# A change to a kernel

A Trainium2 kernel in raw Bass. Each change is traced through the code before it is run; then its result is given, and at the end why.

## The inputs

From the reference program:

~~~python
D_MODEL = 1024
BATCH = 1
SEQ = 512
DEPTH = 2
GRID_W = 64
CTX_LEN = 256
N_MIXERS = 3
CHUNK = 64
CONV_K = 3
Q_BLOCK = 128
ROPE_BASE = 10000.0
EPS = 1e-6
ADA_CHUNKS = 6
GDN_HEADS = 8
GDN_HEAD_K = 128
GDN_HEAD_V = 128
GDN_KW = GDN_HEADS * GDN_HEAD_K
GDN_VW = GDN_HEADS * GDN_HEAD_V
GDN_IN = 2 * GDN_KW + 2 * GDN_VW + 4 * GDN_HEADS
SSD_INNER = 2 * D_MODEL
SSD_HEAD_DIM = 64
SSD_HEADS = SSD_INNER // SSD_HEAD_DIM
SSD_GROUPS = 8
SSD_STATE = 128
SSD_GN = SSD_GROUPS * SSD_STATE
SSD_CONV_CH = SSD_INNER + 2 * SSD_GN
SSD_IN = SSD_INNER + SSD_CONV_CH + 2 * SSD_HEADS
MLA_HEADS = 16
MLA_NOPE = 64
MLA_ROPE = 32
MLA_V = 64
MLA_Q_RANK = 768
MLA_KV_RANK = 256
MLA_IN = MLA_Q_RANK + MLA_KV_RANK + MLA_ROPE
N_EXPERTS = 16
EXPERT_FF = 1024
EC_CAPACITY = 2
F32 = jnp.float32
FOX_HEADS = 8
FOX_HEAD_DIM = 64
FOX_WIDTH = FOX_HEADS * FOX_HEAD_DIM
POOL_WINDOWS = (2, 4, 8, 16)
POOL_GROUPS = len(POOL_WINDOWS)
POOL_WIDTH = D_MODEL - FOX_WIDTH
LRU_WIDTH = D_MODEL
def setup_inputs(seed=0):
    out = dict(first_inputs(seed))
    for name, value in second_inputs(seed + 1).items():
        if name != "x":
            out[name + "_2"] = value
    return out
def setup_inputs(seed=0):
    import zlib
    import numpy as np
    out = dict(_drawn_inputs(seed))
    spreads = {}
    factors = {'gdn_norm_g': 2.979,
     'ssd_conv_b': 3.357,
     'ssd_d': 3.058,
     'od_b_a_2': 58.953,
     'od_b_x_2': 25.003,
     'norm2_g': 2.932}
    for name, (base, spread) in spreads.items():
        noise = np.random.default_rng([zlib.crc32(name.encode()), seed]).standard_normal(out[name].shape)
        drawn = base * np.exp(spread * noise) if base else spread * noise
        out[name] = __import__('jax').numpy.asarray(drawn.astype(out[name].dtype))
    for name, factor in factors.items():
        out[name] = (out[name] * factor).astype(out[name].dtype)
    return out
~~~

## The kernel

This version passes the check below. Parts that the changes do not touch are left out, as marked.

~~~python
from contextlib import ExitStack, contextmanager
import numpy as np
import concourse.bass as bass
from concourse import mybir
F32 = mybir.dt.float32
U32 = mybir.dt.uint32
ALU = mybir.AluOpType
ACT = mybir.ActivationFunctionType
AX = mybir.AxisListType
P = 128
D = 1024
KT = D // P
HALF_K = KT // 2
NX, NC = 512, 256
T = NX + NC
TC, TX = NC // P, NX // P
TT = TC + TX
EPS = 1e-6
SLOT = 4096
GH, GK = 8, 128
SH, SP_, SG, SN = 32, 64, 8, 128
# ... lines 22 to 24 left out
CAPX, CAPC = 2 * NX // NE, 2 * NC // NE
CAP = CAPX + CAPC
FH, FD = 8, 64
# ... lines 28 to 31 left out
FWD, BWD = 0, 1
GROUP = 32
# ... lines 34 to 47 left out
class Ring:
# ... lines 49 to 55 left out
        self.slot, self.before, self.times, self.turn = [], [], [], []
        self.last, self.count, self.turns, self.wide, self.next = {}, {}, {}, 0, 0
# ... lines 58 to 74 left out
        self.last[slot] = n
    def place(self, slot):
        return self.buf[:, slot, :] if slot < self.slots else self.extra[:, slot - self.slots, :]
    def part(self, slot, shape):
        flat = self.place(slot)[:, 0:int(np.prod(shape[1:]))]
        return flat.rearrange("p (a b) -> p a b", b=shape[2]) if len(shape) == 3 else flat
    def parts(self, n):
# ... lines 82 to 84 left out
        _, a, b = sources[0].shape
# ... lines 86 to 92 left out
        _, a, b = sources[0].shape
# ... lines 94 to 117 left out
class Core:
    def __init__(self, nc, ctx, dram):
        self.nc, self.ctx, self.dram = nc, ctx, dram
        self.bank = [ctx.enter_context(nc.psum_tensor(f"bank{i}", [P, 512], F32)) for i in range(8)]
        self.stages, self.buffers = 0, 0
    def sb(self, ctx, name, *shape):
        self.buffers += 1
        return ctx.enter_context(self.nc.sbuf_tensor(f"{name}_b{self.buffers}", [P, *shape], F32))
# ... lines 126 to 140 left out
def flat_rows(ap):
    names = " ".join("abcdef"[:len(ap.shape)])
    flat = ap.rearrange(f"{names} -> ({names})") if len(ap.shape) > 1 else ap
    return flat.rearrange("(r p) -> r p", p=P)
def constants(core):
    nc, ctx, dram = core.nc, core.ctx, core.dram
    core.ident = core.sb(ctx, "ident", P)
    core.ones = core.sb(ctx, "ones", P)
    core.tri = core.sb(ctx, "tri", 2, P)
    core.strict = core.sb(ctx, "strict", 2, P)
    core.level = core.sb(ctx, "level", len(LEVELS), P)
    core.iota = core.sb(ctx, "iota", 2 * CAPX)
    core.zero = core.sb(ctx, "zero", 1)
    core.eps = core.sb(ctx, "eps", 1)
    pieces, at = {}, 0
    for name, _ in VECTORS:
# ... lines 157 to 160 left out
    core.cols = core.sb(ctx, "cols", groups * P)
    core.col0 = {name: first for name, (first, _) in pieces.items()}
    width = {n: int(np.prod(dram[n].shape)) for n in HEADED}
    heads = core.sb(ctx, "heads", sum(width.values()))
    core.head, first = {}, 0
    for n in HEADED:
        core.head[n] = heads[:, first:first + width[n]]
        first += width[n]
    core.c2 = core.sb(ctx, "c2", KT, 2)
# ... lines 170 to 177 left out
    with ExitStack() as own:
        rows = core.sb(own, "vector_rows", groups, P)
        with core.stage("rows_loaded", "rows_blank", "made", "turned", "copied") as (
# ... lines 181 to 232 left out
            def _(pe):
                pe.wait_ge(made, 3)
                pe.wait_ge(rows_loaded, 16 * (len(copies) + len(HEADED)))
                for g in range(groups):
                    last = pe.transpose(core.bank[0][:, g * P:(g + 1) * P], rows[:, g, :], core.ident[:])
                last.then_inc(turned, 1)
            @block.scalar
            def _(act):
                act.wait_ge(copied, 1)
                for i, name in enumerate(("c", "c_ctx")):
                    first = core.col0[name]
                    act.activation(core.c2[:, :, i], core.cols[:, first:first + KT], ACT.Silu)
def columns(core, name, index=0, count=KT):
# ... lines 246 to 249 left out
def ada_multiply(core, pe, bank, name):
    w = core.ring.view(name)
    for k in range(KT):
        group = slice(GROUP * (k % TILES), GROUP * (k % TILES) + GROUP)
        last = pe.matmul(bank[group, :], core.c32[:, k, :], w[:, k, :], start=(k < TILES), stop=(k >= KT - TILES))
# ... lines 255 to 257 left out
        last = pe.matmul(target[:, 2 * c:2 * c + 2], rows[:, c * P:(c + 1) * P], core.ada_pick[:], start=True, stop=True)
    return last
def ada_bias(core, layer, first, last):
    at = core.col0["ada_b"] + 48 * layer
    return core.cols[:, at + first:at + last].unsqueeze(2).to_broadcast([P, last - first, 2])
def ada_factor(core, dve, layer, n):
    norm, chunk = (("norm1_g", 1), ("norm2_g", 4))[n]
    g = columns(core, norm, layer).unsqueeze(2).to_broadcast([P, KT, 2])
# ... lines 266 to 268 left out
def ada(core, X):
    mod = core.mods[0]
    with ExitStack() as own, core.stage("moved", "m", "turned", "laid") as (block, moved, m, turned, laid):
# ... lines 272 to 294 left out
        def _(dve):
# ... lines 296 to 298 left out
            dve.tensor_reduce(core.ada_pick[:], core.ident[:].rearrange("p (q i) -> p i q", i=GROUP)[:, 0:2, :], AX.X,
# ... lines 300 to 309 left out
class Renorm:
    POST = ("post_squared", "post_mean", "post_rooted", "post_inverse", "gained", "joined")
    PRE = ("squared", "mean", "rooted", "inverse", "scaled_on_scalar", "scaled_on_vector", "turned",
           "moved_on_scalar", "moved_on_vector")
    def __init__(self, core, own, sems, groups, X, ready, bank, junk, xn=None, hT=None, factor=None, shift=None, M=None,
# ... lines 315 to 317 left out
        self.core, self.groups, self.X, self.M, self.gain, self.residual = core, groups, X, M, gain, residual
        self.ready, self.bank, self.junk, self.xn, self.hT = ready, bank, junk, xn, hT
        self.factor, self.shift, self.scalar_rows, self.free = factor, shift, scalar_rows, free
        n = sum(len(g) for g in groups)
        self.ss, self.rms, self.inv = (core.sb(own, x, n) for x in ("sum_squares", "rms", "inverse_rms"))
# ... lines 323 to 328 left out
    def numbers(self, g):
        return slice(self.first(g), self.first(g + 1))
    def rows(self, g):
        return [(q, self.first(g) + q, t) for q, t in enumerate(self.groups[g])]
# ... lines 333 to 336 left out
    def square(self, act, source, sums, n, sem):
        if self.junked:
            act.wait_ge(*self.junked)
        act.activation(self.junk, source, ACT.Square, accum_out=sums[:, n:n + 1]).then_inc(sem, 1)
# ... lines 341 to 345 left out
    def post_root(self, act, g):
        c = self.numbers(g)
        act.wait_ge(self.sem["post_mean"], g + 1)
        act.activation(self.post_rms[:, c], self.post_ss[:, c], ACT.Sqrt).then_inc(self.sem["post_rooted"], 1)
# ... lines 350 to 353 left out
    def post_inverse(self, dve, g):
# ... lines 355 to 363 left out
        dve.reciprocal(self.post_inv[:, c], self.post_rms[:, c]).then_inc(self.sem["post_inverse"], 1)
# ... lines 365 to 379 left out
    def pre_square(self, act, g):
        for q, n, t in self.rows(g):
            self.wait_joined(act, g, q)
            self.square(act, self.X(t), self.ss, n, self.sem["squared"])
    def pre_root(self, act, g):
        c = self.numbers(g)
        act.wait_ge(self.sem["mean"], g + 1)
        act.activation(self.rms[:, c], self.ss[:, c], ACT.Sqrt).then_inc(self.sem["rooted"], 1)
    def pre_inverse(self, dve, g):
        c = self.numbers(g)
        dve.wait_ge(self.sem["squared"], c.stop)
        dve.tensor_scalar(self.ss[:, c], self.ss[:, c], 1.0 / D, EPS, ALU.mult, ALU.add) \
            .then_inc(self.sem["mean"], 1)
        dve.wait_ge(self.sem["rooted"], g + 1)
        dve.reciprocal(self.inv[:, c], self.rms[:, c]).then_inc(self.sem["inverse"], 1)
# ... lines 395 to 415 left out
    def turn(self, pe, g, after=None):
        for q, n, t in self.rows(g):
# ... lines 418 to 421 left out
            for i in range(2):
                for k in range(4):
                    c = (4 * i + k) * P
                    last = pe.transpose(self.bank(g, q, i)[:, k * P:(k + 1) * P], self.xn(g, q, t)[:, c:c + P],
                                        self.core.ident[:])
                last.then_inc(self.sem["turned"], 1)
    def move_on_scalar(self, act, g):
        for q, n, t in self.rows(g):
            act.wait_ge(self.sem["turned"], 2 * n + 1)
            for k in range(4):
                source, target = self.bank(g, q, 0)[:, k * P:(k + 1) * P], self.hT(t)[:, k, :]
                f = self.factor(t)[:, k:k + 1]
                if self.shift:
                    last = act.activation(target, source, ACT.Identity, scale=f, bias=self.shift(t)[:, k:k + 1])
# ... lines 436 to 438 left out
    def move_on_vector(self, dve, g):
        for q, n, t in self.rows(g):
# ... lines 441 to 447 left out
            else:
                last = dve.tensor_tensor(self.hT(t)[:, 4:8, :], bank[:].rearrange("p (k c) -> p k c", c=P),
                                         self.factor(t)[:, 4:8].unsqueeze(2).to_broadcast([P, 4, P]), ALU.mult)
            last.then_inc(self.sem["moved_on_vector"], 1)
def norm_rows(core, X, groups, sources, hT, factor, shift, xn, last_load, gain_source=None, loaded_before=None):
# ... lines 453 to 504 left out
CV = T + 2
HALF_T = T // 2
SEQ0 = NC + 2
def chunk_cols(t):
    return t * P + (0 if t < TC else 2)
CONV_ORDER = (1, 2, 4, 6, 7, 5, 3)
# ... lines 511 to 516 stand in the diff
        firsts = products = combined = 0
        for u, (_, _, _, kind, _) in enumerate(units):
            parts = [("tile", 0, h) for h in range(2)] + [("tile", 1, h) for h in range(2)]
            if kind == "late":
                parts = [("late", side, 0) for side in range(2)]
# ... lines 522 to 530 stand in the diff
                    products += 1
                self.place[u, part] = (len(self.slots), products)
                self.slots.append((u, part))
            self.made.append((firsts, combined))
            if self.seven(u):
                firsts += 1
# ... lines 537 to 544 left out
        return max(n for (v, _), (_, n) in self.place.items() if v == u)
# ... lines 546 to 552 left out
def conv_project(core, hT, units, taps, bias, last_load, token_blocks, S, side=(), complete=False, skip=None, chain=None, claim=None):
    nc = core.nc
    with ExitStack() as own, core.stage("product", "token_sums", "weight_sums", "first_copied", "combined", "padded",
                                        "blank", "convolved", "activated", "squared", "summed", "rooted", "inverted",
# ... lines 557 to 560 left out
            squared, summed, rooted, inverted, spread, turned, stored, normed, side_done, side_copied, side_turned,
            side_moved, side_added, *chain_sems):
        decays = DecayChain(core, own, *chain) if chain else None
        if decays:
            decays.begin(chain_sems)
        kinds = [unit[3] for unit in units]
# ... lines 567 to 574 stand in the diff
        N = len(units)
        table = ConvTable(units, len(side))
# ... lines 577 to 586 stand in the diff
            return 2 * sum(not table.seven(v) for v in range(u)) + tile + 1
        def post_bank(side, h):
            return core.bank[4 + 2 * side + h]
        def acc(u, part, n):
            return core.bank[table.bank(u, part)][:, 0:n]
        def weights(u):
            name, c, _, _, _ = units[u]
            w = core.ring.view(name)
            a, b = slice(c * P, (c + 1) * P), slice((c + 1) * P, (c + 2) * P)
            return w[:, 0:HALF_K, a], w[:, HALF_K:KT, a], w[:, 0:HALF_K, b], w[:, HALF_K:KT, b]
        def halves_of(r, first_half):
            if first_half:
                return ((r[:, 1:1 + NC], 0, NC), (r[:, SEQ0 + 1:SEQ0 + 1 + HALF_T - NC], NC, HALF_T))
            return ((r[:, SEQ0 + 1 + HALF_T - NC:CV + 1], 0, HALF_T),)
# ... lines 601 to 606 left out
        def _(pool):
            pool.memset(raw[:, :, 0:1], 0.0)
            pool.memset(raw[:, :, NC + 1:NC + 3], 0.0)
            pool.memset(raw[:, :, CV + 1:CV + 2], 0.0).then_inc(blank, 1)
        @block.tensor
        def _(pe):
# ... lines 613 to 625 left out
            def side_product(j):
                if j < len(side):
                    load = "ada{}_{}".format(*side[j])
                    core.ring.wait(pe, load)
                    u = j // 2
                    wait_bank(u, ("side", j, 0))
                    ada_multiply(core, pe, core.bank[table.bank(u, ("side", j, 0))], load).then_inc(side_done, 1)
            def side_turn(j):
                if j < len(side):
                    pe.wait_ge(side_copied, j + 1)
                    ada_turn(core, pe, core.bank[table.bank(j // 2, ("side", j, 0))][:, 0:8], side_rows[:, j % 2, :]) \
                        .then_inc(side_turned, 1)
# ... lines 638 to 665 left out
            def turn(u, tile):
                if u < 0 or kinds[u] != "turn":
                    return
                n = tiles_before(u, "turn") + tile
                pe.wait_ge(activated, 2 * u + tile + 1)
                wait_post_banks(u, tile)
                for h, (a, b) in enumerate(turn_runs):
                    for t in range(a, b):
                        last = pe.transpose(post_bank(tile, h)[:, (t - a) * P:(t - a + 1) * P],
                                            cv[:, tile, chunk_cols(t):chunk_cols(t) + P], core.ident[:])
                last.then_inc(turned, 1)
            def wait_post_banks(u, tile):
                if tiles_before(u, "turn"):
# ... lines 679 to 715 stand in the diff
            if decays:
                decays.multiply(pe, hT)
            for u, (name, _, _, kind, _) in enumerate(units):
                if u == 0 or units[u - 1][0] != name:
                    core.ring.wait(pe, name)
                side_product(2 * u)
# ... lines 722 to 727 left out
                elif u == 0:
                    plain(u, 0, 0)
                    plain(u, 0, 1)
                    side_turn(2 * u)
                    side_product(2 * u + 1)
                    if decays:
                        decays.turn(pe)
                    plain(u, 1, 0)
                    plain(u, 1, 1)
                    side_turn(2 * u + 1)
                else:
# ... lines 739 to 745 stand in the diff
                    if decays and u == 1:
# ... lines 747 to 758 stand in the diff
                    posts(u - 1, 2)
            for place in range(3):
                posts(N - 1, place)
        @block.scalar
        def _(act):
            def copy_side(j):
                if j < len(side):
                    act.wait_ge(side_done, j + 1)
                    act.sem_inc(core.ring.used_up("ada{}_{}".format(*side[j])), 1)
                    if j >= 2:
                        act.wait_ge(side_turned, j - 1)
                    act.activation(side_rows[:, j % 2, :], core.bank[table.bank(j // 2, ("side", j, 0))][:],
                                   ACT.Copy).then_inc(side_copied, 1)
            def move_side(j):
                if j < len(side):
                    layer, n = side[j]
                    act.wait_ge(side_turned, j + 1)
                    act.activation(core.mods[layer][:, 4 * n:4 * n + 4, :].rearrange("p c i -> p (c i)"),
                                   core.bank[table.bank(j // 2, ("side", j, 0))][:, 0:8], ACT.Copy).then_inc(side_moved, 1)
            def lay(u, tile):
# ... lines 779 to 781 left out
                if kinds[u] == "late":
# ... lines 783 to 794 left out
            def silu(u, tile):
                _, _, ch, kind, target = units[u]
                cols = late_cols if kind == "late" else slice(0, CV)
                act.wait_ge(convolved, 3 * (2 * u + tile + 1))
                out = target[tile] if kind in ("plain", "late") else cv[:, tile, cols]
                act.activation(out, cv[:, tile, cols], ACT.Silu,
                               bias=bias(ch + tile) if bias else 0.0).then_inc(activated, 1)
            def root(u):
# ... lines 803 to 812 stand in the diff
                if table.seven(u):
                    part = ("product", 1, 0)
                    act.wait_ge(product, table.product(u, part))
                    if table.seven(u - 1):
                        act.wait_ge(combined, table.combined(u - 1, "u2"))
                    act.activation(first[:], acc(u, part, HALF_T), ACT.Copy).then_inc(first_copied, 1)
                elif u == 0:
                    lay(0, 0)
                if u:
                    silu(u - 1, 0)
# ... lines 823 to 836 stand in the diff
                    if kinds[u] == "late":
                        lay(u, 1)
                    root(u - 1)
            silu(N - 1, 0)
            silu(N - 1, 1)
            root(N - 1)
        @block.vector
        def _(dve):
# ... lines 845 to 902 left out
            def convolve(u, tile):
                _, _, ch, kind, _ = units[u]
                n = 2 * u + tile
                lo, hi = (SEQ0, SEQ0 + NX) if kind == "late" else (0, CV)
# ... lines 907 to 911 left out
                if u:
                    dve.wait_ge(activated, n - 1)
                    if kinds[u - 1] == "turn":
                        dve.wait_ge(turned, tiles_before(u - 1, "turn") + tile + 1)
                    elif kinds[u - 1] == "unit":
                        dve.wait_ge(normed, tiles_before(u - 1, "unit") + tile + 1)
# ... lines 918 to 922 left out
                dve.scalar_tensor_tensor(out=y, in0=r[:, lo + 2:hi + 2], scalar=taps(2, ch + tile), in1=y, op0=ALU.mult,
                                         op1=ALU.add).then_inc(convolved, 1)
            def square(u, tile):
                if u < 0 or kinds[u] != "unit":
                    return
# ... lines 928 to 934 stand in the diff
                    return
                n = tiles_before(u, "unit")
# ... lines 937 to 954 stand in the diff
                    return
                dve.wait_ge(turned, tiles_before(u, "turn") + tile + 1)
                for h, (a, b) in enumerate(turn_runs):
                    view = post_bank(tile, h)[:, 0:(b - a) * P]
                    if skip:
# ... lines 960 to 1017 left out
class Narrow:
    def __init__(self, core, own, n, tokens, banks):
        self.core, self.n = core, n
        self.lane = 32 if n <= 32 else 64
        self.tiles = P // self.lane
        self.runs = [(i * (tokens // len(banks)), (i + 1) * (tokens // len(banks))) for i in range(len(banks))]
        self.banks = [core.bank[b] for b in banks]
        self.pad = core.sb(own, "narrow_weight", KT, self.lane)
        self.pick = core.sb(own, "narrow_pick", n)
        self.parts = core.sb(own, "narrow_parts", tokens)
    def lay(self, dve, laid):
        if self.n < self.lane:
            dve.memset(self.pad[:], 0.0).then_inc(laid, 1)
        dve.tensor_reduce(self.pick[:], self.core.ident[:].rearrange("p (q i) -> p i q", i=self.lane)[:, 0:self.n, :],
                          AX.X, ALU.add).then_inc(laid, 1)
    def fill(self, dve, laid, w):
        if self.n < self.lane:
            dve.wait_ge(laid, 2)
            dve.tensor_copy(self.pad[:, :, 0:self.n], w).then_inc(laid, 1)
    def ready(self, pe, laid):
        pe.wait_ge(laid, 3 if self.n < self.lane else 1)
    def multiply(self, pe, w, hT, multiplied):
        weight = self.pad if self.n < self.lane else w
        for (a, b), bank in zip(self.runs, self.banks):
            for k in range(KT):
                lane = slice(self.lane * (k % self.tiles), self.lane * (k % self.tiles + 1))
                last = pe.matmul(bank[lane, 0:b - a], weight[:, k, :], hT[:, k, a:b], start=(k < self.tiles),
                                 stop=(k >= KT - self.tiles))
            last.then_inc(multiplied, 1)
    def copy(self, dve, multiplied, copied):
        for r, ((a, b), bank) in enumerate(zip(self.runs, self.banks)):
            dve.wait_ge(multiplied, r + 1)
            dve.tensor_copy(self.parts[:, a:b], bank[:, 0:b - a]).then_inc(copied, 1)
    def turn(self, pe, acc, copied):
        for r, (a, b) in enumerate(self.runs):
            pe.wait_ge(copied, r + 1)
            for t in range(a // P, b // P):
                last = pe.matmul(acc[:, t, :], self.parts[:, t * P:(t + 1) * P], self.pick[:], start=True, stop=True)
# ... lines 1056 to 1065 left out
class DecayChain:
    NAMES = ("narrow_laid", "narrow_multiplied", "narrow_copied", "narrow_turned", "decay_on_vector",
             "decay_on_scalar", "decay_summed")
    def __init__(self, core, own, load, H, bias, a_log, dec, with_beta):
        n = 2 * H
        self.core, self.load, self.H, self.n, self.bias, self.a_log, self.dec = core, load, H, n, bias, a_log, dec
# ... lines 1072 to 1078 left out
        self.sums = core.bank[6][:, 0:TT * n].rearrange("p (t d h) -> p t d h", d=2, h=H)
        self.wholes = core.bank[7][:, 0:TT * n].rearrange("p (t n) -> p t n", n=n)
    def begin(self, sems):
        (self.laid, self.multiplied, self.copied, self.turned, self.on_vector, self.on_scalar, self.summed) = sems
    def flat(self, v):
        return v[:].rearrange("p t d h -> p t (d h)")
    def multiply(self, pe, hT):
        self.core.ring.wait(pe, self.load)
        self.narrow.ready(pe, self.laid)
        self.narrow.multiply(pe, self.core.ring.view(self.load), hT, self.multiplied)
    def turn(self, pe):
# ... lines 1090 to 1101 stand in the diff
            pe.wait_ge(self.on_scalar, 4)
    def wait_last_banks(self, pe):
        pe.wait_ge(self.on_vector, 7)
        pe.wait_ge(self.on_scalar, 5 if self.with_beta else 4)
    def fill(self, dve):
        self.narrow.lay(dve, self.laid)
# ... lines 1108 to 1111 left out
    def gates(self, dve):
        x, ax, done = self.x, self.ax, self.on_vector
        dve.wait_ge(self.turned, 1)
        dve.tensor_tensor(x[:], self.acc[:, :, self.first:], self.bias.unsqueeze(1).to_broadcast([P, TT, self.n]),
# ... lines 1116 to 1121 left out
        step = self.flat(self.dec.step)
        dve.tensor_tensor(step, x[:], self.ex[:], ALU.add).then_inc(done, 1)
        dve.wait_ge(done, 4)
        dve.scalar_tensor_tensor(out=self.flat(self.dec.g), in0=step, scalar=-1.0,
                                 in1=self.a[:].unsqueeze(1).to_broadcast([P, TT, self.n]), op0=ALU.mult,
                                 op1=ALU.mult).then_inc(done, 1)
    def differences(self, dve):
        dve.wait_ge(self.summed, 1)
        dve.tensor_copy(self.dec.cum[:], self.sums).then_inc(self.on_vector, 1)
        dve.wait_ge(self.on_vector, 6)
        dve.tensor_tensor(self.ex[:], self.wholes, self.flat(self.dec.cum), ALU.subtract).then_inc(self.on_vector, 1)
    def steps_to_end(self, dve):
        if not self.with_beta:
            dve.wait_ge(self.on_scalar, 4)
            dve.tensor_tensor(self.dec.to_end[:], self.dec.to_end[:], self.dec.step[:], ALU.mult)
    def softplus(self, act):
# ... lines 1138 to 1141 left out
        act.activation(self.ex[:], self.ex[:], ACT.Ln, bias=self.core.ones[:, 0:1]).then_inc(self.on_scalar, 1)
        if self.with_beta:
            act.activation(self.flat(self.dec.beta), self.acc[:, :, 0:self.n], ACT.Sigmoid).then_inc(self.on_scalar, 1)
    def exponentials(self, act):
        act.wait_ge(self.on_vector, 7)
        act.activation(self.dec.from_start[:], self.dec.cum[:], ACT.Exp)
        act.activation(self.flat(self.dec.to_end), self.ex[:], ACT.Exp)
        act.activation(self.flat(self.dec.whole), self.wholes, ACT.Exp).then_inc(self.on_scalar, 1)
GQ = 4
def delta_scan(core, qT, kT, V, O, dec, h0, last_load):
# ... lines 1152 to 1162 left out
    SMALL, TOP = LEVELS[:-1], LEVELS[-1]
    POM = ["a1", "a2", "attn"] + [f"a{s}" for s in SMALL[2:]]
    halves = (slice(0, TOP), slice(TOP, P))
# ... lines 1166 to 1169 left out
    with ExitStack() as own, core.stage("pe_f", "pe_b", "dve_f", "dve_b", "act_f", "act_b", "pool_f", "pool_b",
# ... lines 1171 to 1189 left out
        unit = core.sb(own, "d_unit", TOP)
# ... lines 1191 to 1202 left out
        flat = "p h c -> p (h c)"
        def wide(x, d, t):
            return x[:, t, d, h0:h0 + GQ].unsqueeze(2).to_broadcast([P, GQ, P])
        def over_heads(m):
            return m.unsqueeze(1).to_broadcast([P, GQ, P])
        def over_small(m):
            return m.unsqueeze(1).to_broadcast([P, GQ, TOP])
# ... lines 1210 to 1238 left out
        def _(pool):
            def attention(s):
                for d in (FWD, BWD):
# ... lines 1242 to 1244 left out
                    pool.tensor_tensor(AT[:, d], G[:, d], over_heads(core.tri[:, d, :]), ALU.mult) \
                        .then_inc(pom[d].sem, 1)
            for s in steps():
                for n, size in enumerate(SMALL):
# ... lines 1249 to 1264 left out
        def _(pe):
# ... lines 1266 to 1274 left out
            def turned(d, s, size):
                if size == TOP:
                    for h in range(GQ):
                        last = pe.transpose(B[d][3][:, h, :], U[:, d, h, :], core.ident[:])
                else:
                    for pair in range(GQ // 2):
                        both = slice(2 * pair, 2 * pair + 2)
                        last = pe.transpose(small_bank(d, 3)[:, both, :].rearrange("p h c -> p (h c)"),
                                            UW[:, d, 0, both, :].rearrange("p h c -> p (h c)"), core.ident[:])
# ... lines 1284 to 1295 left out
            def first_sums():
                for d in (FWD, BWD):
                    t = ORDER[d][0]
                    for h in range(GQ):
                        last = pe.matmul(B[d][0][:, h, :], dec.g[:, t, d, h0 + h:h0 + h + 1].to_broadcast([P, P]),
                                         core.tri[:, d, :], start=True, stop=True)
                    last.then_inc(first_rows[d], 1)
            def gram(d, s):
                if not own_gram(d, s):
                    return
                cols = slice(chunk_cols(ORDER[d][s]), chunk_cols(ORDER[d][s]) + P)
# ... lines 1307 to 1310 left out
            pe.transpose(B[BWD][3][0:ROWS, 0, :], dec.cum[:].rearrange("p t d h -> p (t d h)"), core.ident[:]) \
# ... lines 1312 to 1314 left out
            for s in steps():
                for d in (FWD, BWD):
                    cols = slice(chunk_cols(ORDER[d][s]), chunk_cols(ORDER[d][s]) + P)
# ... lines 1318 to 1320 left out
                for d in (FWD, BWD):
                    cols = slice(chunk_cols(ORDER[d][s]), chunk_cols(ORDER[d][s]) + P)
# ... lines 1323 to 1326 left out
                    for h in range(GQ):
                        last = pe.transpose(B[d][0][:, h, :], kT[:, h, cols], core.ident[:])
# ... lines 1329 to 1335 left out
                for d in (FWD, BWD):
# ... lines 1337 to 1341 left out
                    for h in range(GQ):
                        for rows in halves:
                            last = pe.matmul(small_bank(d, 1)[rows, h, :], A[rows, d, 0, h, :], unit[rows, :],
                                             start=True, stop=True)
                    last.then_inc(pem[d].sem, 1)
                for n, size in enumerate(LEVELS):
# ... lines 1348 to 1395 left out
        def _(act):
            for s in steps():
                for d in (FWD, BWD):
# ... lines 1399 to 1407 left out
                    for h in range(GQ):
                        last = act.activation(G[:, d, h, :], rows[:, h, :], ACT.Abs, scale=-1.0,
                                              bias=dec.cum[:, t, d, h0 + h:h0 + h + 1])
# ... lines 1411 to 1447 left out
        def _(dve):
            def beside(d, s, size):
# ... lines 1450 to 1465 left out
                elif size == 8:
                    wait(dve, dvm[d], s, "rest")
                    dve.tensor_tensor(R[:, d], R[:, d], wide(dec.beta, d, t), ALU.mult).then_inc(dvm[d].sem, 1)
# ... lines 1469 to 1504 left out
            for s in steps():
# ... lines 1506 to 1542 left out
                for d in (FWD, BWD):
# ... lines 1544 to 1550 left out
                    dve.tensor_tensor(S[:, d], S[:, d], wide(dec.whole, d, t), ALU.mult).then_inc(dvm[d].sem, 1)
# ... lines 1552 to 1563 left out
def gemm_seven(core, src, groups, tiles, evac, last_load, T, on_scalar=False, tail=None, heads=None):
# ... lines 1565 to 1573 left out
    with ExitStack() as own, core.stage("token_sums", "weight_sums", "plain", "product", "combined", "first_copied",
# ... lines 1575 to 1593 left out
        def sums(i):
# ... lines 1595 to 1732 left out
        def _(dve):
# ... lines 1734 to 1743 left out
            def add_third(i):
# ... lines 1745 to 1747 left out
                dve.tensor_tensor(sums(i)[2], A11, A21, ALU.subtract).then_inc(token_sums, 1)
# ... lines 1749 to 1824 left out
    def __init__(self, core, own, X, M, gain_source, hT=None, factor=None, out=None):
        self.core, self.X, self.M, self.gain_source, self.hT = core, X, M, gain_source, hT
# ... lines 1827 to 1853 left out
        self.core, self.X, self.source, self.first, self.xn, self.hT, self.junk = core, X, source, first, xn, hT, junk
# ... lines 1855 to 1899 left out
        self.core, self.y, self.yT, self.gate, self.streams, self.first = core, y, yT, gate, streams, first
# ... lines 1901 to 1905 left out
        self.tiles, self.cols, self.moved, self.combined = tiles, cols, moved, combined
# ... lines 1907 to 1946 left out
class DeltaHeads(Heads):
# ... lines 1948 to 1953 left out
    def start_scalar(self, act, part):
        count = TT * GH // 2
        for n in range(part * count, part * count + count):
            if n:
                act.wait_ge(self.squared, n)
            t, h = n // GH, n % GH
            act.activation(self.junk[:], self.y[:, t, h * GK:(h + 1) * GK], ACT.Square,
                           accum_out=self.ss[:, n:n + 1]).then_inc(self.squared, 1)
    def on_scalar(self, act, v):
        if v == 0:
            act.wait_ge(self.mean, 1)
            act.activation(self.rms[:], self.ss[:], ACT.Sqrt).then_inc(self.rooted, 1)
    def on_vector(self, dve, v):
        if v == 0:
            dve.wait_ge(self.squared, TT * GH)
            dve.tensor_scalar(self.ss[:], self.ss[:], 1.0 / GK, EPS, ALU.mult, ALU.add).then_inc(self.mean, 1)
            dve.wait_ge(self.rooted, 1)
            dve.reciprocal(self.inv[:], self.rms[:]).then_inc(self.inverse, 1)
# ... lines 1972 to 1980 left out
    def move_on_scalar(self, act, v, side, banks, rows=(0, 1)):
# ... lines 1982 to 1986 left out
    def move_on_vector(self, dve, v, side, banks, rows=(0, 1)):
# ... lines 1988 to 1997 left out
class BlockHeads(Heads):
    def __init__(self, core, own, kept, y, yT, gate):
        super().__init__(core, own, y, yT, gate, 1, TC)
        self.parts = core.sb(own, "row_squares", TX, SI // 512)
# ... lines 2002 to 2006 left out
    def on_scalar(self, act, v):
        j = self.cols[v]
        for q, n, t in self.rows(v):
            act.wait_ge(self.gated, n + 1)
            if n:
                act.wait_ge(self.squared, n)
            act.activation(self.junk[:], self.y[:, t, j * 512:(j + 1) * 512], ACT.Square,
                           accum_out=self.parts[:, t, j:j + 1]).then_inc(self.squared, 1)
# ... lines 2015 to 2022 left out
    def move_on_scalar(self, act, v, side, banks, rows=(0, 1)):
# ... lines 2024 to 2030 left out
    def move_on_vector(self, dve, v, side, banks, rows=(0, 1)):
# ... lines 2032 to 2037 left out
    def end_scalar(self, act):
        act.wait_ge(self.mean, 2)
        act.activation(self.rms[:], self.rms[:], ACT.Sqrt).then_inc(self.rooted, 1)
    def end_vector(self, dve):
        dve.wait_ge(self.squared, 2 * len(self.tiles))
        dve.tensor_reduce(self.rms[:], self.parts[:], AX.X, ALU.add).then_inc(self.mean, 1)
        dve.wait_ge(self.mean, 1)
        dve.tensor_scalar(self.rms[:], self.rms[:], 1.0 / SI, EPS, ALU.mult, ALU.add).then_inc(self.mean, 1)
        dve.wait_ge(self.rooted, 1)
        dve.reciprocal(self.inv, self.rms[:]).then_inc(self.inverse, 1)
def add_scaled(X, gate, inv, tmp):
    def evac(dve, linked, j, r, t, part):
        cols = slice(j * 512, (j + 1) * 512)
# ... lines 2051 to 2056 left out
        cols = slice(j * width, (j + 1) * width)
# ... lines 2058 to 2191 left out
def even_project(core, hT, QT, KT_, U, V, uT, nlf, last_load):
    groups, lead = len(WINDOWS), WINDOWS[-1]
    with ExitStack() as own, core.stage("projected", "moved", "made", "summed", "mixed", "counted", "gate_on_vector",
# ... lines 2195 to 2215 left out
        def _(pe):
# ... lines 2217 to 2234 left out
            for g in range(groups):
                pe.wait_ge(moved, 2 * EVEN_BANKS + g + 1)
                pe.wait_ge(summed, g + 1)
                pe.matmul(core.bank[g][:], w[:, g, :], pooled[:, g, :], start=True, stop=True).then_inc(mixed, 1)
        @block.scalar
        def _(act):
            for n, (name, c, target) in enumerate(jobs):
# ... lines 2242 to 2246 left out
                if n == 12:
# ... lines 2248 to 2250 left out
                    act.activation(fa[:], fa[:], ACT.Ln, bias=core.ones[:, 0:1]).then_inc(gate_on_scalar, 1)
        @block.vector
        def _(dve):
# ... lines 2254 to 2265 left out
            for g, window in enumerate(WINDOWS):
# ... lines 2267 to 2275 left out
                dve.tensor_tensor(pooled[:, g, :], pooled[:, g, :], U[:, g, lead:], ALU.subtract) \
                    .then_inc(summed, 1)
            narrow.copy(dve, multiplied, copied)
            dve.sem_inc(core.ring.used_up("ev_f"), 1)
            bias = core.head["ev_b_f_2"].unsqueeze(1).to_broadcast([P, TX, FH])
            dve.wait_ge(gate_turned, 1)
            dve.tensor_tensor(fx[:], facc, bias, ALU.add).then_inc(gate_on_vector, 1)
# ... lines 2283 to 2296 left out
def forgetting_attention(core, QT, KT_, V, nlf, aT, last_load):
    pairs, parts = FH // 2, NX // FD
    units = [(p, s) for p in range(pairs) for s in range(parts)]
    DEPTH = 3
    with ExitStack() as own, core.stage("crow", "laid", "scored", "added", "maxed", "exped", "inverted", "normed",
# ... lines 2302 to 2327 left out
        def _(pe):
# ... lines 2329 to 2345 left out
            def values(p):
                pe.wait_ge(moved, parts * (p + 1))
# ... lines 2348 to 2397 left out
        def _(dve):
            def norm(u):
                b, w = u % DEPTH, width(u)
                dve.wait_ge(exped, u + 1)
                dve.reciprocal(ri[:, b:b + 1], sm[:, b:b + 1]).then_inc(inverted, 1)
                dve.wait_ge(inverted, u + 1)
# ... lines 2404 to 2428 left out
def odd_mix(core, hT, raw, xr, gate, y, last_load):
    tiles = LD // P
    taps = core.col0["od_conv_w_2"]
    with ExitStack() as own, core.stage("projected", "moved", "blank", "convolved", "softened", "soft_made", "gates",
# ... lines 2433 to 2481 left out
        def _(act):
# ... lines 2483 to 2493 left out
            act.activation(soft[:, 0, :], soft[:, 0, :], ACT.Ln, bias=core.ones[:, 0:1]).then_inc(soft_made, 1)
            for n in range(KT):
                move(n)
            for k in range(KT):
# ... lines 2498 to 2503 left out
                act.activation(r[:, b, :], core.bank[4 + 2 * b][:], ACT.Sigmoid,
                               bias=columns(core, "od_b_a_2")[:, k:k + 1]).then_inc(opened, 1)
                act.activation(i[:, b, :], core.bank[4 + 2 * b + 1][:], ACT.Sigmoid,
                               bias=columns(core, "od_b_x_2")[:, k:k + 1]).then_inc(opened, 1)
# ... lines 2508 to 2512 left out
                act.wait_ge(squared, k + 1)
                act.activation(th[:, b, :], th[:, b, :], ACT.Sqrt).then_inc(rooted, 1)
            move(2 * KT - 1)
        @block.vector
        def _(dve):
# ... lines 2518 to 2532 left out
            for k in range(KT):
                bias = columns(core, "od_conv_b_2")[:, k:k + 1]
# ... lines 2535 to 2549 left out
            for k in range(KT):
# ... lines 2551 to 2559 left out
                dve.scalar_tensor_tensor(out=TH, in0=TH, scalar=-2.0, in1=DE, op0=ALU.mult,
                                         op1=ALU.mult).then_inc(squared, 1)
                dve.wait_ge(rooted, k + 1)
# ... lines 2563 to 2691 left out
def expert_order():
    order = []
# ... lines 2694 to 2875 left out
def ssd_scan(core, BT, CT, XS, Y, dec, g0, last_load):
    PE_BACK, POOL_BACK, DVE_OUT = ["bturn", "state"], ["te", "fade"], ["within", "scaled", "out"]
    ACT_FRONT, DVE_FRONT = ["gap", "decay"], ["cbm", "w"]
    with ExitStack() as own, core.stage(
# ... lines 2880 to 2907 left out
        bank = [[core.bank[4 * d + i] for i in range(4)] for d in (FWD, BWD)]
# ... lines 2909 to 2945 left out
        def _(pe):
# ... lines 2947 to 2957 left out
            for u, (s, g) in enumerate(units):
                f = u - first
                for d in (FWD, BWD):
# ... lines 2961 to 2965 left out
                    pe.transpose(bank[d][1][:, 0:P], BT[:, g, cols], core.ident[:]).then_inc(peb[d].sem, 1)
# ... lines 2967 to 2992 left out
        def _(act):
            act.wait_ge(rows_turned, 1)
            act.activation(turned[:].rearrange("p n c -> p (n c)"), bank[FWD][0][:, 0:2 * P], ACT.Copy).then_inc(rows_copied, 1)
            for u in range(len(units)):
# ... lines 2997 to 3004 left out
                for d in (FWD, BWD):
# ... lines 3006 to 3009 left out
                    for r in range(SR):
                        last = act.activation(E[:, d, f % 2, r, :], RW[:, d, f % 2, r, :], ACT.Abs, scale=-1.0,
                                              bias=head(dec.cum, d, t, g, r))
# ... lines 3013 to 3016 left out
        def _(pool):
# ... lines 3018 to 3026 left out
            for u in range(len(units)):
                f = u + 1 - first
                if 0 <= f < len(units) - first:
                    for d in (FWD, BWD):
# ... lines 3031 to 3033 left out
                        pool.tensor_tensor(XD[:, d, f % 2], XS[:, t, SR * g:SR * (g + 1), :],
                                           wide(dec.step, d, t, g, SP_), ALU.mult).then_inc(pof[d].sem, 1)
# ... lines 3036 to 3151 left out
def first_norm(core, own, source, last_load, X=None):
# ... lines 3153 to 3155 left out
        before = core.input_loaded if X is not None else None
# ... lines 3157 to 3167 left out
def gdn_layer(core, kept):
    O = kept.rearrange("p (t h c) -> p t h c", t=TT, h=GH)
    with ExitStack() as own:
        hT = first_norm(core, own, None, f"ada0_{ADA_FIRST - 1}", kept.rearrange("p (t n) -> p t n", t=TT))
        with ExitStack() as scans:
            dec = Decays(core, scans, "gdn", GH)
# ... lines 3174 to 3210 left out
def ssd_layer(core, kept):
    Y = kept.rearrange("p (t h c) -> p t h c", t=TX, h=SH)
    with ExitStack() as own:
        hT = first_norm(core, own, lambda t: core.x_dram[t * P:(t + 1) * P, :], f"moe0_{NE - 1}_down1")
        with ExitStack() as scans:
            dec = Decays(core, scans, "ssd", SH)
# ... lines 3217 to 3270 left out
def moe_layer(core, layer, tiles, hT):
    nt = len(tiles)
    sets = [(list(range(TC, TT)), CAPX, 0, NC)]
    parts = [(0, 0, CAPX)]
# ... lines 3275 to 3278 left out
        core.ring.extra = core.sb(own, "weight_ring_extra", core.ring.slots, SLOT)
# ... lines 3280 to 3286 left out
        core.ring.extra = None
def copy_parts(M):
    return lambda dve, linked, j, r, t, part: dve.tensor_copy(M[:, t, j * 512:(j + 1) * 512], part)
def swiglu_layer(core, X, M, hT, layer, following):
    with ExitStack() as own:
# ... lines 3292 to 3294 left out
        T = M[:].rearrange("p t n -> p (t n)").rearrange("p (i k n) -> p i k n", i=4, n=NX // 2)
# ... lines 3296 to 3341 left out
def program(nc, dram, out):
    with ExitStack() as ctx:
        core = Core(nc, ctx, dram)
        core.ring = Ring(nc, ctx, 3)
        core.x_dram = nc.dram_tensor("residual", (T, D), F32, kind="Internal").ap()
        core.row_dram = nc.dram_tensor("decay_rows", ((TT - TC) * 2 * SH, P), F32, kind="Internal").ap()
        core.h_dram = nc.dram_tensor("normed", (T, D), F32, kind="Internal").ap()
        plan(core)
        constants(core)
        second = (core.sb(ctx, "mod", 48, 2), core.sb(ctx, "factor", 2, KT, 2))
# ... lines 3352 to 3363 left out
        core.mod, core.factor = second
# ... lines 3365 to 3389 left out
~~~

## The check

Each version is built for the chip and then run in the instruction-level simulator with its race detector on. The run must end, and the outputs must be finite and agree with the reference within bounds. A version can fail by a data race, a semaphore race, a deadlock, NaN or inf, wrong values, a read of memory that it has not written, or a refusal by the build. The simulator fills memory that was never written with NaN and refuses most reads of bytes that still belong to an earlier tile. The race detector takes semaphore waits and drains, with what follows from them, as order. Queue order serves between TensorE's matmuls and transposes, except in the row-tile case below; on another engine it does not order a compute instruction's write after an earlier compute instruction's read, whatever the distance. It also counts as data races, when nothing orders them, two engines on one PSUM bank and 32-partition quadrant, reads included; two matmuls from different row tiles of one tiling mode into one bank and quadrant; and two Pool instructions in which different Q7 cores both read or both write the same 16 partitions, the cores being counted from each operand's start partition. A wait on an engine's compute instruction covers its earlier compute instructions. Most reads of SBUF or PSUM bytes last written under another tensor's name are refused, padding included.

## Change 1, to the kernel above

~~~diff
--- before.py
+++ after.py
@@ -511,6 +511,7 @@
 CONV_MADE = ("c11", "u2", "u3", "c21", "u4", "c22", "c12")
 CONV_TAKES = {2: "c11", 6: "u2", 7: "u3", 4: "c21", 5: "c22", 3: "c12"}
 CONV_BANKS = 4
+HALF_CV = CV // 2
 class ConvTable:
     def __init__(self, units, sides):
         self.units, self.slots, self.place, self.made = units, [], {}, []
@@ -522,9 +523,10 @@
             elif u:
                 parts = [("product", x, 0) for x in CONV_ORDER]
             order = []
+            second = 2 if len(parts) == 4 else 4
             for n, part in enumerate(parts):
-                if n in (0, 2) and 2 * u + n // 2 < sides:
-                    order.append(("side", 2 * u + n // 2, 0))
+                if n in (0, second) and 2 * u + (n > 0) < sides:
+                    order.append(("side", 2 * u + (n > 0), 0))
                 order.append(part)
             for part in order:
                 if part[0] != "side":
@@ -567,8 +569,7 @@
         raw = core.sb(own, "conv_in", 2, CV + 2)
         cv = core.sb(own, "conv_out", 2, CV)
         sq = core.sb(own, "conv_square", 2, CV) if "unit" in kinds else None
-        rt = core.sb(own, "conv_root", 2 * TT) if "unit" in kinds else None
-        iv = core.sb(own, "conv_inverse", 2 * TT) if "unit" in kinds else None
+        rt, iv = (sq[:, tile, 0:HALF_CV] for tile in range(2)) if sq else (None, None)
         first = core.sb(own, "conv_first", HALF_T)
         U = core.sb(own, "conv_parts", 3, HALF_T)
         side_rows = core.sb(own, "side_rows", 2, 512) if side else None
@@ -577,10 +578,11 @@
         A = slice(0, HALF_T)
         B = slice(HALF_T, 2 * HALF_T)
         B11, B12, B21, B22 = (hT[:, k:k + HALF_K, n] for k in (0, HALF_K) for n in (A, B))
-        SUMS = slice(448, 448 + 2 * TT)
+        square_sums = core.bank[7][:, 0:HALF_CV]
+        quarters = [(tile, h, slice(GROUP * (2 * tile + h), GROUP * (2 * tile + h + 1)),
+                     slice(h * HALF_CV, (h + 1) * HALF_CV)) for tile in range(2) for h in range(2)]
         late_cols = slice(SEQ0, SEQ0 + NX)
         turn_runs = ((0, 4), (4, TT))
-        unit_runs = ((0, 2, 0, 0), (2, 4, 0, 2 * P), (4, TT, 1, 0))
         def tiles_before(u, kind):
             return 2 * sum(k == kind for k in kinds[:u])
         def padded_at(u, tile):
@@ -679,37 +681,30 @@
                     pe.wait_ge(stored, tiles_before(u, "turn") - 2 + tile + 1)
                 if tiles_before(u, "unit"):
                     pe.wait_ge(normed, tiles_before(u, "unit") - 2 + tile + 1)
-            def sum_squares(u, tile):
+            def sum_squares(u):
                 if u < 0 or kinds[u] != "unit":
                     return
-                n = tiles_before(u, "unit") + tile
-                pe.wait_ge(squared, n + 1)
-                if n >= 2:
-                    pe.wait_ge(rooted, n // 2)
-                wait_post_banks(u, 0)
-                for t in range(TT):
-                    at = SUMS.start + tile * TT + t
-                    last = pe.matmul(core.bank[5][:, at:at + 1], sq[:, tile, chunk_cols(t):chunk_cols(t) + P],
-                                     core.ones[:, 0:1], start=True, stop=True)
+                n = tiles_before(u, "unit")
+                pe.wait_ge(squared, n + 2)
+                wait_post_banks(u, 1)
+                for tile, h, lane, cols in quarters:
+                    last = pe.matmul(square_sums[lane, :], core.ones[:, 0:GROUP], sq[:, tile, cols], start=True, stop=True)
                 last.then_inc(summed, 1)
             def spread_inverse(u, tile):
                 if u < 0 or kinds[u] != "unit":
                     return
                 pe.wait_ge(inverted, tiles_before(u, "unit") // 2 + 1)
                 wait_post_banks(u, tile)
-                for h, (a, b) in enumerate(turn_runs):
-                    for t in range(a, b):
-                        at = tile * TT + t
-                        last = pe.matmul(post_bank(tile, h)[:, (t - a) * P:(t - a + 1) * P],
-                                         iv[:, at:at + 1].to_broadcast([P, P]), core.ident[:], start=True, stop=True)
+                for _, h, lane, _ in quarters[2 * tile:2 * tile + 2]:
+                    pick = core.ident[lane, lane.start:lane.start + 1].to_broadcast([GROUP, P])
+                    last = pe.matmul(post_bank(tile, h)[:, 0:HALF_CV], pick, iv[lane, :], start=True, stop=True)
                 last.then_inc(spread, 1)
             def posts(u, place):
                 if place == 0:
                     turn(u, 0)
-                    sum_squares(u, 0)
                 elif place == 1:
                     turn(u, 1)
-                    sum_squares(u, 1)
+                    sum_squares(u)
                 elif place == 2:
                     spread_inverse(u, 0)
                     spread_inverse(u, 1)
@@ -739,7 +734,6 @@
                     seventh(u, 1)
                     seventh(u, 2)
                     side_turn(2 * u)
-                    side_product(2 * u + 1)
                     if u == 1:
                         pe.wait_ge(token_sums, 4)
                     seventh(u, 4)
@@ -747,12 +741,13 @@
                         decays.sum(pe)
                     pe.wait_ge(weight_sums, 4 * table.first(u))
                     seventh(u, 6)
-                    side_turn(2 * u + 1)
+                    side_product(2 * u + 1)
                     if decays and u == 1:
                         decays.wait_first_bank(pe)
                         decays.wait_last_banks(pe)
                     posts(u - 1, 0)
                     seventh(u, 7)
+                    side_turn(2 * u + 1)
                     posts(u - 1, 1)
                     seventh(u, 5)
                     seventh(u, 3)
@@ -803,10 +798,10 @@
                 if u < 0 or kinds[u] != "unit":
                     return
                 n = tiles_before(u, "unit")
-                act.wait_ge(summed, n + 2)
+                act.wait_ge(summed, n // 2 + 1)
                 if n:
                     act.wait_ge(inverted, n // 2)
-                act.activation(rt[:], core.bank[5][:, SUMS], ACT.Sqrt, bias=core.eps[:, 0:1]).then_inc(rooted, 1)
+                act.activation(rt, square_sums, ACT.Sqrt, bias=core.eps[:, 0:1]).then_inc(rooted, 1)
             act.wait_ge(blank, 1)
             for u in range(N):
                 copy_side(2 * u)
@@ -823,14 +818,15 @@
                 if kinds[u] == "late":
                     lay(u, 0)
                 move_side(2 * u)
-                copy_side(2 * u + 1)
                 if u == 0:
+                    copy_side(1)
                     lay(0, 1)
                     move_side(1)
                     if decays:
                         decays.softplus(act)
                 if u:
                     silu(u - 1, 1)
+                    copy_side(2 * u + 1)
                     move_side(2 * u + 1)
                     if decays and u == 1:
                         decays.exponentials(act)
@@ -928,7 +924,7 @@
                 n = tiles_before(u, "unit") + tile
                 dve.wait_ge(activated, 2 * u + tile + 1)
                 if n >= 2:
-                    dve.wait_ge(summed, n - 1)
+                    dve.wait_ge(summed, n // 2)
                 dve.tensor_tensor(sq[:, tile, :], cv[:, tile, :], cv[:, tile, :], ALU.mult).then_inc(squared, 1)
             def invert(u):
                 if u < 0 or kinds[u] != "unit":
@@ -937,18 +933,16 @@
                 dve.wait_ge(rooted, n // 2 + 1)
                 if n:
                     dve.wait_ge(spread, n)
-                dve.reciprocal(iv[:], rt[:]).then_inc(inverted, 1)
+                dve.reciprocal(iv, rt).then_inc(inverted, 1)
             def norm(u):
                 if u < 0 or kinds[u] != "unit":
                     return
                 for tile in range(2):
                     goal, scale = units[u][4][tile]
                     dve.wait_ge(spread, tiles_before(u, "unit") + tile + 1)
-                    for a, b, h, at in unit_runs:
-                        cols = slice(chunk_cols(a), chunk_cols(a) + (b - a) * P)
+                    for _, h, _, cols in quarters[2 * tile:2 * tile + 2]:
                         last = dve.scalar_tensor_tensor(out=goal[:, cols], in0=cv[:, tile, cols], scalar=scale,
-                                                        in1=post_bank(tile, h)[:, at:at + (b - a) * P], op0=ALU.mult,
-                                                        op1=ALU.mult)
+                                                        in1=post_bank(tile, h)[:, 0:HALF_CV], op0=ALU.mult, op1=ALU.mult)
                     last.then_inc(normed, 1)
             def store(u, tile):
                 if u < 0 or kinds[u] != "turn":
@@ -1090,12 +1084,9 @@
         self.narrow.turn(pe, self.acc, self.copied).then_inc(self.turned, 1)
     def sum(self, pe):
         pe.wait_ge(self.on_vector, 5)
-        g = self.flat(self.dec.g)
-        for t in range(TT):
-            for d in (FWD, BWD):
-                pe.matmul(self.sums[:, t, d, :], self.core.tri[:, d, :], self.dec.g[:, t, d, :], start=True, stop=True)
-            last = pe.matmul(self.wholes[:, t, :], self.core.ones[:], g[:, t, :], start=True, stop=True)
-        last.then_inc(self.summed, 1)
+        for d in (FWD, BWD):
+            pe.matmul(self.sums[:, :, d, :], self.core.tri[:, d, :], self.dec.g[:, :, d, :], start=True, stop=True)
+        pe.matmul(self.wholes, self.core.ones[:], self.flat(self.dec.g), start=True, stop=True).then_inc(self.summed, 1)
     def wait_first_bank(self, pe):
         pe.wait_ge(self.on_vector, 1)
         if self.with_beta:
~~~

### Trace

**Step 1. The hunks, in order.**
- `HALF_CV = CV // 2` is a new constant: CV = 770, so 385.
- `ConvTable`: the second side slot of a seven-product unit moves from before part index 2 to before index 4. Four-part units keep index 2.
- `rt`, `iv` become slices of `sq` (tile 0 and tile 1, columns 0:385) in place of own buffers.
- `SUMS` in bank 5 gives way to `square_sums`, bank 7 columns 0:385, in four 32-partition lanes. `unit_runs` goes.
- `sum_squares(u)` runs once per unit, and `summed` rises by one per unit. `spread_inverse` uses 32-row matmuls.
- PE seventh branch: `side_product(2u+1)` moves after `seventh(u, 6)`. `side_turn(2u+1)` moves after the decay waits, `posts(u-1, 0)` and `seventh(u, 7)`.
- ACT: `root` waits `summed` n//2+1. For u > 0, `copy_side(2u+1)` moves after `silu(u-1, 1)`.
- DVE: `square`, `invert` and `norm` get new counts, buffers and columns.
- `DecayChain.sum`: twelve plus six matmuls become two plus one, in banks 6 and 7.

**Step 2. Slot table against PE order.** With both sides, a seven unit's order is side, 1, 2, 4, 6, side', 7, 5, 3. The PE issues `side_product(2u)`, 1, 2, 4, 6, `side_product(2u+1)`, 7, 5, 3, which is the same sequence. The lines computing the bank are left out. Taking four banks in rotation, 6 reuses side's bank, side' reuses product 1's (freed by the ACT copy), 7 reuses 2's (freed at c11), and 5 reuses 4's, freed at c21 after u3 takes product 7, already issued. None of these waits on a later product.

**Step 3. Are the square sums right?** Each matmul has K = 128, M = 32, N = 385 and lands in lanes 0, 32, 64 and 96 of bank 7. These are column tiles in different quadrants, each `start=True`, and 385 fp32 fit the 512 of a bank. Columns 256 and 257 now count too. `raw` is zeroed at 257:259, and `convolve` for a non-late unit covers 0:CV, so `cv` and `sq` are written there. Values are finite, and the root adds eps. The ACT reads all 128 partitions, all written by the four lanes.

**Step 4. Aliasing of `rt` and `iv` with `sq`.** ACT writes `rt` after `summed`, whose matmuls are the last readers of both squares. DVE writes `iv` after `rooted`. PE reads `iv` after `inverted`. A later unit's `square` overwrites both: does DVE queue order alone stand there? No. `norm` waits `spread`, which follows `inverted`, and `convolve(u, tile)` of the next unit waits `normed`, so `norm` was issued before that unit can be activated and squared. Both the reciprocal's read and the PE's reads are covered by a wait.

**Step 5. The spread.** `ident[lane, lane.start:lane.start+1]` is 1 only at the lane's first row, so each output row equals `iv[lane.start, :]`. Row tiles 0, 1, 2, 3 go to banks 4, 5, 6, 7, one each. Bank 7 was read by ACT for the root; `inverted` follows `rooted`, so this write is ordered. Earlier units' DVE reads of bank 7 are covered by `wait_post_banks(u, 1)`. `norm` reads one PSUM input and writes goal columns 0:385 and 385:770. `delta_scan` reads those tensors to chunk_cols(5)+128 = 770, so the width suffices there.

**Step 6. Decay sums.** With H = 8 the outputs are [P, 6, 8] at stride 16, twice, and [P, 6, 16] = 96 columns. With H = 32 the whole is 384. The second `start=True` clears bits, not data, and nothing accumulates. `summed` sits on the last matmul and covers the earlier ones. Arithmetic is unchanged.

**Step 7. The moved side turn at u = 1.** The PE stream now reads: `side_product(3)`, then `decays.wait_first_bank(pe)`, `decays.wait_last_banks(pe)`, `posts(0, 0)`, `seventh(1, 7)`, `side_turn(3)`. Which increment does `wait_last_banks` need? It holds `pe.wait_ge(self.on_scalar, 5 if self.with_beta else 4)`.

Counting `on_scalar`: some of `softplus` is left out, but `wait_first_bank` with beta waits for 4, to protect `acc`, which the Sigmoid reads last. The Sigmoid's is the final increment of `softplus`, so it is the 4th and the Ln the 3rd. The 5th is then in `exponentials`: `act.activation(self.flat(self.dec.whole), self.wholes, ACT.Exp).then_inc(self.on_scalar, 1)`. Without beta the same increment is the 4th, and `steps_to_end` waits 4 for `to_end`, which agrees. The wait is also needed by its purpose, since `exponentials` reads bank 7.

**Step 8. The ACT side at u = 1.** The order is `silu(0, 1)`, `copy_side(3)`, `move_side(3)`, then `decays.exponentials(act)`. `move_side(3)` has `act.wait_ge(side_turned, 4)`. The fourth `side_turned` comes only from PE's `side_turn(3)`. That stands behind `wait_last_banks`, which needs `exponentials`, which stands behind `move_side(3)`. Each queue runs its waits in order, so the cycle closes: PE waits for `on_scalar` 5 (or 4), ACT waits for `side_turned` 4. Before the change `side_turn(2 * u + 1)` preceded the decay waits, so the cycle did not exist.

**Step 9. Does the condition hold?** The cycle needs `decays` set and at least four sides in one call, with unit 1 in the seventh branch. That branch itself contains the `decays and u == 1` lines. The call lines are left out. The u = 0 branch interleaves `side_turn` with `decays.turn`, and `gdn_layer` starts after `ada0_{ADA_FIRST - 1}`, so the remaining modulation pieces of two layers (48 columns, four per piece, twelve pieces each) must be produced somewhere. `conv_project` is the printed place that writes `core.mods[layer]` piece by piece. Four or more sides with the gdn chain is very likely, though not shown.

**Step 10. Other waits of the move.** For u ≥ 2, `side_turn(2u+1)` needs `silu(u-1, 1)` and the copy. `posts(u-1, 1)` right after it already needs that silu, directly for a "turn" unit and through `squared` for a "unit" one, so nothing new blocks. `copy_side(j)` still waits `side_turned` j-1 before reusing `side_rows`.

**Step 11. Weighing.** The numeric changes and the aliasing trace clean. The one fault is the cross wait at u = 1 between `wait_last_banks` and `move_side(3)`, certain on every schedule once the call has four sides and a chain. The forecast is a hang in the first delta layer. The remaining doubt is the unseen call's side list.

Verdict before the run: it deadlocks (chance of passing: 9 in 100).

### Result

The version deadlocked.

~~~text
DeadlockException: Deadlock detected!
simulate(): machine quiescent with 12 timeline(s) still parked — deadlock:
  Core 0: PE waits for ACT, ACT waits for PE.
  Core 0: PE is stuck at I-680 (EventSemaphore, just before kernel.py:665): decay_on_scalar_s4 (Sem142) is 4 and must be >= 5. ACT I-1073 (Activation, kernel.py:1140) would add 1, but comes 4 instructions after I-1069, where ACT is stuck.
  Core 0: ACT is stuck at I-1069 (Activation, kernel.py:771): side_turned_s4 (Sem134) is 3 and must be >= 4. PE I-689 (Matmult, kernel.py:258) would add 1, but comes 8 instructions after I-680, where PE is stuck; 6 more instructions would add to it.
  Core 0: PL is stuck at I-1513 (EventSemaphore, just before kernel.py:132): barrier_Pool_Activation_PE_DVE_SP_gather (Sem96) is 0 and must be >= 4
~~~

## Trying a fix

Step 8 found this cycle: PE I-680 needs `decay_on_scalar` 5 from ACT I-1073, queued behind I-1069, whose `side_turned` 4 comes from PE I-689. `exponentials` must precede `move_side(3)`; reordering ACT keeps the later PE turn that the change wanted.

~~~diff
--- before.py
+++ after.py
@@ -828,7 +828,7 @@
                     silu(u - 1, 1)
                     copy_side(2 * u + 1)
-                    move_side(2 * u + 1)
                     if decays and u == 1:
                         decays.exponentials(act)
+                    move_side(2 * u + 1)
                     if kinds[u] == "late":
                         lay(u, 1)
~~~

PE had already passed its wait for `on_vector` 7 when it stopped, so `exponentials` can run with `side_turned` still at 3; its fifth increment then frees PE to reach `side_turn(3)`. No count or buffer moves. The remaining risk is a fault that the hang hid: the square sums in bank 7, the aliased `rt` and `iv`, or the gap columns of the normalised output. Those traced clean over printed lines, so a pass is likely. Chance of passing: 83 in 100.

The patched version passed the check.

The run confirms that the hang is gone and that no hidden fault stops the check; the patched version was not run on a chip. The patch cures the cycle and keeps change 1 whole. It gives up no order that change 1 allowed: there `side_turn(3)` already stands behind PE's own waits for `on_vector` 7 and `on_scalar` 5, so `move_side(3)` could never run before `exponentials`. Moving `side_turn(2 * u + 1)` back ahead of the decay waits would also break the cycle, but would undo that part of change 1.

## Why change 1 failed

The rule comes from the code and the message: waits on one engine's stream are met in order. Before change 1, `side_turn(2 * u + 1)` preceded both decay waits, which protected the ACT order. The Trainium skill's hang-debugging page names an unsatisfiable set of semaphore waits as a cause of kernel hangs, so a chip would hang too (not run).

The trace in hindsight. Steps 7 and 8 decided it, with the right pair of waits.

Step 9 rested on left-out call lines and guessed four or more sides. The message settles this by showing a wait for a fourth side turn. Step 7 inferred the softplus counts across left-out lines, and the value in the message fits. Step 2 assumed a four-bank rotation with the bank line unseen. Steps 3 and 5 also rested on left-out lines, those of `convolve` and those that make the goal tensors, so "over printed lines" in the forecast of the fix says too much. The patched version keeps the slot table, square sums, aliasing, spread and decay sums of steps 2 to 6, so the check accepts them together. The trace named no second fault, and the run showed none.

To carry over. When a producer on one engine's queue is moved past a wait, list what the other engine must pass before it can meet that wait, and check that none of it needs the moved producer.
